# A change to a kernel

A Trainium2 kernel in raw Bass. Each change is traced through the code before it is run; then its result is given, and at the end why.

## The inputs

From the reference program:

~~~python
D_MODEL = 1024
BATCH = 1
SEQ = 2048
DEPTH = 1
ATTN_HEADS = 8
KV_HEADS = 2
Q_PER_KV = ATTN_HEADS // KV_HEADS
HEAD_DIM = 64
D_ATTN = ATTN_HEADS * HEAD_DIM
D_KV = KV_HEADS * HEAD_DIM
WINDOW = 128
BLOCK = 128
NUM_BUCKETS = 32
MAX_DISTANCE = 128
D_SSM = 512
SSM_GROUP = 16
N_SSM_GROUPS = D_SSM // SSM_GROUP
SSM_STATE = 64
N_DIRS = 2
N_BRANCHES = 2
EPS = 1e-6
NEG_INF = -1e30
D_IN = D_ATTN + 2 * D_KV + D_ATTN + 2 * D_SSM + N_BRANCHES * D_MODEL
SPLITS = (D_ATTN,
          D_ATTN + D_KV,
          D_ATTN + 2 * D_KV,
          2 * D_ATTN + 2 * D_KV,
          2 * D_ATTN + 2 * D_KV + D_SSM,
          2 * D_ATTN + 2 * D_KV + 2 * D_SSM)
D_MIX = D_MODEL
ATTN_HEADS_2 = 4
QK_NOPE_DIM = 128
QK_ROPE_DIM = 64
QK_HEAD_DIM = QK_NOPE_DIM + QK_ROPE_DIM
V_HEAD_DIM = 128
ATTN_WIDTH = ATTN_HEADS_2 * V_HEAD_DIM
Q_LORA_RANK = 256
KV_LORA_RANK = 128
ROPE_THETA = 10000.0
Q_BLOCK = 128
LRU_WIDTH = D_MIX - ATTN_WIDTH
LRU_HEADS = 4
CONV_WIDTH = 4
LRU_C = 8.0
def setup_inputs(seed=0):
    out = dict(first_inputs(seed))
    for name, value in second_inputs(seed + 1).items():
        if name != "x":
            out[name + "_2"] = value
    return out
def setup_inputs(seed=0):
    import zlib
    import numpy as np
    out = dict(_drawn_inputs(seed))
    spreads = {}
    factors = {'norm_gain': 5.748,
     'b_gate': 8.0,
     'attn_sink': 8.0,
     'ssm_a_re': 64.0,
     'ssm_a_im': 2.793,
     'ssm_log_dt': 2.903,
     'ssm_b_re': 3.746,
     'ssm_b_im': 3.616,
     'ssm_c_re': 3.399,
     'ssm_c_im': 3.391,
     'b_glu': 8.0,
     'norm1_g_2': 3.147,
     'q_a_norm_2': 7.001,
     'kv_a_norm_2': 4.613,
     'q_norm_2': 8.0,
     'k_norm_2': 8.0,
     'lru_ba_2': 28.549,
     'lru_bx_2': 20.953,
     'attn_out_norm_2': 11.848,
     'lru_out_norm_2': 11.089,
     'b_router_group_2': 17.292,
     'b_router_expert_2': 20.927,
     'conv_b_2': 2.756,
     'norm2_g_2': 4.729}
    for name, (base, spread) in spreads.items():
        noise = np.random.default_rng([zlib.crc32(name.encode()), seed]).standard_normal(out[name].shape)
        drawn = base * np.exp(spread * noise) if base else spread * noise
        out[name] = __import__('jax').numpy.asarray(drawn.astype(out[name].dtype))
    for name, factor in factors.items():
        out[name] = (out[name] * factor).astype(out[name].dtype)
    return out
~~~

## The kernel

This version passes the check below. Parts that the changes do not touch are left out, as marked.

~~~python
from contextlib import ExitStack
import numpy as np
import concourse.bass as bass
from concourse import mybir
F32 = mybir.dt.float32
I32 = mybir.dt.int32
U32 = mybir.dt.uint32
ALU = mybir.AluOpType
ACT = mybir.ActivationFunctionType
AX = mybir.AxisListType
ADD, SUB, MUL, MAX, MIN = ALU.add, ALU.subtract, ALU.mult, ALU.max, ALU.min
BYP = ALU.bypass
S, D, EPS = 2048, 1024, 1e-6
NT = S // 128
# ... lines 15 to 30 left out
    def inc(self, name, *event, by=1):
        self.count[name] = self.count.get(name, 0) + by
        if event:
            self.value[(name,) + event] = self.count[name]
        return self.sem(name), by
    def dma(self, name, *event):
        return self.inc(name, *event, by=16)
    def at(self, name, *event):
        if any(isinstance(x, int) and x < 0 for x in event):
            return self.sem(name), 0
        return self.sem(name), self.value[(name,) + event] if self.emits else 0
# ... lines 42 to 56 left out
        self.do, self.seen = engine, {}
    def wait_ge(self, sem, value):
        if value > self.seen.get(sem.name, 0):
            self.seen[sem.name] = value
            self.do.wait_ge(sem, value)
def build(nc, T, out):
    ctx = ExitStack()
    with ctx:
        K = Counts(nc, ctx)
        inc, dma, at, last = K.inc, K.dma, K.at, K.last
        arena = ctx.enter_context(nc.sbuf_tensor("arena", [128, 207 * 256], F32))
        pst = ctx.enter_context(nc.psum_tensor("pst", [128, 8, 512], F32))
        def reg(kb, *shape):
            o = int(round(kb * 256))
            n = 1
            for x in shape:
                n *= x
            assert o + n <= 207 * 256, (kb, shape)
            v = arena[:, o:o + n]
            if len(shape) == 2:
                v = v.rearrange("p (a b) -> p a b", a=shape[0])
            if len(shape) == 3:
                v = v.rearrange("p (a b c) -> p a b c", a=shape[0], b=shape[1])
            return v
# ... lines 81 to 94 left out
        def bank(i, n=512):
            return pst[:, i, 0:n]
        def bc(a, dim, shape):
            return a.unsqueeze(dim).to_broadcast(shape)
        def own(e, s):
            e.wait_ge(*last(s))
            return e.do
        def mm(t, o, pairs):
            for i, (l, r) in enumerate(pairs):
                x = t.do.matmul(o, l, r, start=(i == 0), stop=(i == len(pairs) - 1))
            return x
        def trs(t, pairs):
            for o, i in pairs:
                x = t.do.transpose(o, i, ident[0:i.shape[0], 0:i.shape[0]])
            return x
        def acopy(a, o, i, scale=None, bias=None):
            if scale is None and bias is None:
                return a.do.activation(o, i, ACT.Copy)
            return a.do.activation(o, i, ACT.Identity, bias=0.0 if bias is None else bias,
                                   scale=1.0 if scale is None else scale)
# ... lines 115 to 120 left out
        def tt(v, s, o, a, b, op, *event):
            own(v, s).tensor_tensor(o, a, b, op).then_inc(*inc(s, *event))
# ... lines 123 to 126 left out
        def sq_sum(a, s, junk, i, acc, *event):
            own(a, s).activation(junk, i, ACT.Square, accum_out=acc).then_inc(*inc(s, *event))
        SM = 192
        ident = reg(SM, 128)
        ones = reg(SM + 0.5, 128)
# ... lines 132 to 140 left out
        ss = cols[:, 16:32]
# ... lines 142 to 152 left out
        def po_const(p):
            p.do.memset(ident, 0.0).then_inc(*inc("const_po", "ident0"))
            p.do.memset(tri, 1.0).then_inc(*inc("const_po", "tri0"))
            p.do.memset(ones, 1.0).then_inc(*inc("const_po", "ones"))
# ... lines 157 to 172 left out
        def ac_norm(a):
            for j in range(4):
                a.wait_ge(*at(f"ld_x{j}", "x", j))
                for i in range(4 * j, 4 * j + 4):
                    jk = 4 + 2 * (i % 2)
                    sq_sum(a, "norm_ac", pst[:, jk:jk + 2, :], X[:, i, :], ss[:, i:i + 1], "sq", i)
                for k in range(0, 8, 2):
                    a.wait_ge(*at("ld_fg", "fgains"))
                    a.wait_ge(*at("norm_pe", "hT", j, k))
                    acopy(a, hT[:, k, j * 512:(j + 1) * 512], bank(k % 4),
                          scale=fgains[:, k:k + 1]).then_inc(*inc("norm_ac", "hT", j, k))
        def ve_norm(v):
            for j in range(4):
                v.wait_ge(*at("norm_ac", "sq", 4 * j + 3))
                rsqrt(v, "norm_ve", rin[:, 4 * j:4 * j + 4], ss[:, 4 * j:4 * j + 4], 1.0 / D, 4, "rin", j)
# ... lines 188 to 196 left out
        def te_norm(t):
            t.wait_ge(*at("const_po", "ident"))
            for j in range(4):
                t.wait_ge(*at("norm_ve", "xn", 4 * j + 3))
                for k in range(8):
                    b = k % 4
                    t.wait_ge(*(hT_evac(j, k - 4) if k >= 4 else hT_evac(j - 1, k + 4)))
                    trs(t, [(bank(b)[:, u * 128:(u + 1) * 128], X[:, 4 * j + u, k * 128:(k + 1) * 128])
# ... lines 205 to 209 left out
        def te_u(t):
# ... lines 211 to 214 left out
            t.wait_ge(*at("norm_ac", "sq", 15))
            for n in range(16):
# ... lines 217 to 219 left out
                mm(t, bank(b), [(hT[:, k, hf * 1024 + s:hf * 1024 + 1024:8], w3[:, k, :])
# ... lines 221 to 227 left out
            for g in range(0, G, 2):
                b = (g // 2) % 4
                t.wait_ge(*(at("u_ac", "Ug", g - 8) if g >= 8 else hT_evac(3, 4 + b)))
                trs(t, [(bank(b)[:, (2 * u + hf) * 128:(2 * u + hf + 1) * 128], Ust[:, hf, g + u, :])
                        for u in range(2) for hf in range(2)]).then_inc(*inc("u_pe", "Ug", g))
        def ac_u(a):
            for n in range(16):
                hf, s = n // 8, n % 8
                a.wait_ge(*at("u_pe", "Ust", n))
                acopy(a, Ust[:, hf, :, s * 16:s * 16 + 16],
# ... lines 238 to 246 left out
            for g in range(0, G, 2):
                a.wait_ge(*at("u_pe", "Ug", g))
                acopy(a, Ug[:, g:g + 2, :].rearrange("p a b -> p (a b)"),
# ... lines 250 to 257 left out
        def sp_bias(s):
            s.wait_ge(*at("norm_pe", "hT", 3, 7))
            s.do.dma_start(oh[0:33, :], T["onehot"]).then_inc(*dma("ld_par", "oh"))
            s.do.dma_start(tab[0:32, :], T["rel"]).then_inc(*dma("ld_par", "tab"))
            s.do.dma_start(nsk, T["sink"]).then_inc(*dma("ld_par", "nsk"))
# ... lines 263 to 267 left out
        def ve_bias(v):
            v.wait_ge(*at("norm_pe", "hT", 3, 7))
            v.do.memset(tab[32:33, :], -BIG).then_inc(*inc("bias_ve", "tab"))
            v.wait_ge(*at("ld_par", "nsk"))
            v.do.tensor_scalar(nsk, nsk, -1.0, None, MUL).then_inc(*inc("bias_ve", "nsk"))
        def te_bias_row(t):
            t.wait_ge(*at("ld_par", "nsk"))
            t.wait_ge(*at("bias_ve", "tab"))
            mm(t, bank(3)[0:8, :], [(tab[0:33, :], oh[0:33, :])]).then_inc(*inc("bias_pe", "brow"))
        def te_bias(t):
            t.wait_ge(*at("ld_bias", "biasR"))
            t.wait_ge(*at("bias_po", "rid"))
            for h in range(8):
                t.wait_ge(*at("bias_ac", "bias", h - 3))
                mm(t, bank(h % 3)[:, 0:384], [(rid, biasR[:, h, :])]).then_inc(*inc("bias_pe", "bias", h))
# ... lines 283 to 285 left out
        def ac_bias(a):
            for h in range(8):
                a.wait_ge(*at("bias_pe", "bias", h))
                acopy(a, biasB[:, h, :], bank(h % 3)[:, 0:384]).then_inc(*inc("bias_ac", "bias", h))
# ... lines 290 to 304 left out
        P_ = lambda i: prm[:, i, :]
# ... lines 306 to 331 left out
        def ve_prm(v):
# ... lines 333 to 355 left out
            sh, sq = P_(11), P_(12)
            v.wait_ge(*at("prm_ac", "sin4"))
            tt(v, q, s3, sq, sq, MUL)
# ... lines 359 to 365 left out
            abr, abi, wr = P_(16), P_(17), P_(18)
            tt(v, q, abr, ex, cs, MUL)
            tt(v, q, abi, ex, sn, MUL)
            tt(v, q, wr, V, ex, MUL)
            tt(v, q, wr, em, wr, SUB)
# ... lines 371 to 374 left out
            tt(v, q, s1, wr, are, MUL)
# ... lines 376 to 379 left out
            tt(v, q, s2, wr, aim, MUL)
# ... lines 381 to 422 left out
        def te_proj(t, n):
# ... lines 424 to 430 left out
            mm(t, bank(b), pairs).then_inc(*inc("proj_pe", "tile", n))
# ... lines 432 to 503 left out
        def sp_mat(s):
            for q4 in range(8):
                s.wait_ge(*at("prm_ve", "turns"))
                pw_stored(s, q4 - 1)
                s.do.dma_start(BC.rearrange("p a b c -> p (a b c)"), T["bc"][q4]).then_inc(*dma("ld_bc", "bc", q4))
# ... lines 509 to 538 left out
        def ve_lag(v, q4):
            q, o = "lag_ve", Hs[q4 % 2][:, :, 112:128]
            v.wait_ge(*at("ld_sgn", "dcol"))
            tt(v, q, dd, bc(ident[0:16, 0:16], 1, [16, 4, 16]), bc(dcol[0:16, 4 * q4:4 * q4 + 4], 2, [16, 4, 16]), MUL)
# ... lines 543 to 545 left out
        def ve_mat(v):
            q = "mat_ve"
            v.wait_ge(*at("prm_ve", "turns"))
            for q4 in range(8):
                c8_ = slice(8 * q4, 8 * q4 + 8)
                B1, B2, C1, C2 = (BC[:, k, :, :] for k in range(4))
                v.wait_ge(*at("ld_bc", "bc", q4))
# ... lines 553 to 556 left out
                cr, ci = bc(coef[:, 0, c8_], 2, [128, 8, 16]), bc(coef[:, 1, c8_], 2, [128, 8, 16])
# ... lines 558 to 568 left out
                for d in range(2):
# ... lines 570 to 577 left out
                    tt(v, q, x_, bc(ai, 3, sh_), bc(b2[:, ld, :], 2, sh_), MUL)
                    tt(v, q, o, bc(ar, 3, sh_), bc(b1[:, ld, :], 2, sh_), MUL)
# ... lines 580 to 584 left out
                    ar, ai = bc(ar, 3, sh_), bc(ai, 3, sh_)
                    k1, k2 = bc(C1[:, ld, :], 2, sh_), bc(C2[:, ld, :], 2, sh_)
# ... lines 587 to 597 left out
        def po_rot(p):
            q = "rot_po"
            p.wait_ge(*at("prm_ve", "turns"))
            for q2 in range(16):
# ... lines 602 to 605 left out
                for j in range(8):
                    n = 1 << j
                    uc = bc(Uj[:, 0, j, cl], 2, [128, 4, n])
                    us = bc(Uj[:, 1, j, cl], 2, [128, 4, n])
# ... lines 610 to 653 left out
        def te_s5_first(t, g):
# ... lines 655 to 658 left out
            trs(t, [(bank(1)[:, d * 128:(d + 1) * 128], BA[:, d, :]) for d in range(2)]
# ... lines 660 to 664 left out
        def ac_s5_first(a, g):
# ... lines 666 to 669 left out
            acopy(a, BPT[g % 2].rearrange("p d n -> p (d n)"), bank(1)[:, 0:256]).then_inc(*inc("s5_ac", "bp", g))
# ... lines 671 to 698 left out
        def ve_s5_gates(v, g):
# ... lines 700 to 703 left out
            for d in range(2):
                o = Gs[:, :, 0, 1:257] if d == 0 else Gs[:, :, 1, 255::-1]
                v.do.tensor_tensor(o, bc(Wst[:, d, :], 1, [128, 2, 256]), e[:, :, d, :], MUL
# ... lines 707 to 709 left out
        def te_s5_out(t, g):
# ... lines 711 to 714 left out
            mm(t, y_bank(g), [(Mq[g // 4 % 2][:, g % 4, :], Ug[:, g, :])] +
# ... lines 716 to 733 left out
        def late_tiles():
            made, acc, n = [], 0.0, PRE2
            for _ in range(4 * G + 1):
# ... lines 737 to 743 left out
                made.append(now)
            made[-1] += range(n, 16 * len(PARTS))
            return made
# ... lines 747 to 860 left out
        def te_glu(t):
# ... lines 862 to 864 left out
            for n in range(16):
# ... lines 866 to 872 left out
                mm(t, bank(4 + c), [(w3[:, k, m * 128:(m + 1) * 128], flat2(yT[k][:, 2 * c:2 * c + 2, :]))
# ... lines 874 to 913 left out
        def te_qkv(t):
# ... lines 915 to 917 left out
            for n in range(24):
# ... lines 919 to 923 left out
                if n < 16:
                    x = mm(t, qkv_bank(n), [(wq[:, k, m * 128:(m + 1) * 128], hT[:, k, us]) for k in range(8)])
                elif n < 20:
                    x = mm(t, qkv_bank(n), [(wkv_[:, k, 0:128], hT[:, k, us]) for k in range(8)])
                else:
                    for i in range(4 * u, 4 * u + 4):
                        x = mm(t, qkv_bank(n)[:, i % 4 * 128:(i % 4 + 1) * 128],
# ... lines 931 to 942 left out
        def ac_qkv(a):
            ac_mod(a)
            glu_done(a)
            for n in range(0, 24, 2):
# ... lines 947 to 950 left out
                acopy(a, o, i, scale=scale).then_inc(*inc("qkv_ac", "tile", n))
# ... lines 952 to 970 left out
        def sp_mod(s):
            glu_done(s)
            s.do.dma_start(ccol[:, 0:8], T["c"]).then_inc(*dma("ld_par", "c"))
# ... lines 974 to 981 left out
        def ac_mod(a):
            a.wait_ge(*at("ld_par", "c"))
# ... lines 984 to 1002 left out
        def te_mod(t, c):
# ... lines 1004 to 1006 left out
            if c // 2 in (2, 5):
                mm(t, bank(7), [(ones, m_)]).then_inc(*inc("mod_pe", "strip", c))
            else:
                for m in range(4):
                    x = t.do.matmul(bank(7)[:, m:m + 1], m_[:, m * 128:(m + 1) * 128], ones[:, 0:1], start=True,
# ... lines 1012 to 1104 left out
        def te_win_turn(t, j, u):
# ... lines 1106 to 1110 left out
            trs(t, [(bank(4 + x % 2)[:, i * 128:(i + 1) * 128], Pb[j % 4][:, i, u * 128:(u + 1) * 128])
                    for i in range(4)]).then_inc(*inc("win_pe", "PT", x))
        def any_win_turn(e, j, u):
# ... lines 1114 to 1120 left out
            else:
                acopy(e, PT[x % 4], bank(4 + x % 2)).then_inc(*inc("win_ac", "PT", x))
# ... lines 1123 to 1230 left out
        def te_br(t):
            win_done(t)
            for d in range(8):
                t.wait_ge(*at(f"ld_w{d % 2}", "w_br", d))
                for u in range(4):
                    us = slice(u * 512, (u + 1) * 512)
                    t.wait_ge(*(at("br_ve", "m1", d - 1, u) if d else br_bank_free(2 * u)))
                    mm(t, bank(2 * u), [(BW[d % 2][:, k, :], attnT[:, k, us]) for k in range(4)]
                       ).then_inc(*inc("br_pe", "attn", d, u))
                    t.wait_ge(*(at("br_ve", "m2", d - 1, u) if d else br_bank_free(2 * u + 1)))
                    mm(t, bank(2 * u + 1), [(BW[d % 2][:, 4 + k, :], ssmT[k][:, us]) for k in range(4)]
# ... lines 1242 to 1264 left out
        junk4 = reg(188, 1024)
        ss2, rin2 = cols[:, 144:160], cols[:, 160:176]
        WO = [reg(128, 8, 512), reg(144, 8, 512)]
        def h1_evac(i, hb):
            return at("out_ac" if hb else "out_ve", "h1", i, hb)
# ... lines 1270 to 1282 left out
        def te_out(t):
            br_done(t)
            for i in range(NT):
                for c in range(2):
# ... lines 1287 to 1289 left out
                    mm(t, bank(b), [(mgT(k)[:, i * 128:(i + 1) * 128], WO[c][:, k, :]) for k in range(8)]
# ... lines 1291 to 1293 left out
        def te_out_turn(t, j):
            t.wait_ge(*at("out_ve", "hn", j))
            for hb in range(2):
                b = 4 + 2 * (j % 2) + hb
                t.wait_ge(*h1_evac(j - 2, hb))
                trs(t, [(bank(b)[:, u * 128:(u + 1) * 128], hn[j % 2][:, (4 * hb + u) * 128:(4 * hb + u + 1) * 128])
                        for u in range(4)]).then_inc(*inc("out_pe", "h1", j, hb))
        def ve_out(v):
            q = "out_ve"
            br_done(v)
            for i in range(NT + 2):
# ... lines 1305 to 1321 left out
                if i < NT:
                    v.wait_ge(*at("out_ac", "ss", i))
                    rsqrt(v, q, rin[:, i:i + 1], ss[:, i:i + 1], 1.0 / D, 1)
# ... lines 1325 to 1332 left out
        def ac_out(a):
            q = "out_ac"
            br_done(a)
            for i in range(NT + 2):
                if i < NT:
                    a.wait_ge(*at("out_ve", "x1", i, 1))
                    sq_sum(a, q, junk4, x1[i % 2], ss[:, i:i + 1], "ss", i)
                if i >= 2:
# ... lines 1341 to 1343 left out
                    for u in range(4):
                        k = 4 + u
                        acopy(a, h1T(k)[:, j * 128:(j + 1) * 128], bank(5 + 2 * (j % 2))[:, u * 128:(u + 1) * 128],
                              scale=modc[:, 8 + k:9 + k], bias=modc[:, k:k + 1]
                              ).then_inc(*inc(q, *(["h1", j, 1] if u == 3 else [])))
                if i < NT:
                    a.wait_ge(*at("out_ve", "x2", i))
                    sq_sum(a, q, junk4, x1[i % 2], ss2[:, i:i + 1], "ss2", i)
        def h1_done(e):
            for hb in range(2):
                e.wait_ge(*h1_evac(NT - 1, hb))
# ... lines 1355 to 1423 left out
        def te_ll_project(t, n, g):
            hd, u = n // 4, n % 4
            t.wait_ge(*at(f"ld_w{hd % 2}", "w_lx", hd))
            for hb in range(2):
                t.wait_ge(*h1_evac(4 * u + 3, hb))
            t.wait_ge(*(at("ll_ac", "gl" if g else "xl", n - 1) if n else at("out_ve", "x1", NT - 2, g)))
            mm(t, bank(g), [(LX[hd % 2][:, k, 128 * g:128 * g + 128], h1T(k)[:, part(n)]) for k in range(8)]
               ).then_inc(*inc("ll_pe", "gl" if g else "xl", n))
        def te_ll_gates(t, n):
# ... lines 1433 to 1435 left out
            for g in range(2):
                t.wait_ge(*(at("ll_ac", "i" if g else "r", n - 1) if n else at("out_ve", "x1", NT - 1, g)))
                mm(t, bank(2 + g), [(lw[:, g, hd, :], xc[n % 2])]).then_inc(*inc("ll_pe", "i" if g else "r", n))
        def te_ll_sums(t, n):
            t.wait_ge(*at("ll_ac", "sq", n))
            t.wait_ge(*h1_evac(NT - 1, 1))
            for i in range(4):
                c = 4 * n + i
                x = t.do.matmul(bank(7)[:, c:c + 1], sqd[:, i * 128:(i + 1) * 128], ones[:, 0:1], start=True, stop=True)
            x.then_inc(*inc("ll_pe", "sums", n))
        def te_ll_lat(t, i):
            t.wait_ge(*at("ld_lat", "w_lat"))
            for hb in range(2):
                t.wait_ge(*h1_evac(i, hb))
            t.wait_ge(*(at("ll_ve", "raw", i - 2) if i >= 2 else h1_evac(NT - 2, i)))
            mm(t, bank(4 + i % 2)[:, 0:448], [(h1T(k)[:, i * 128:(i + 1) * 128], WL[:, k, :]) for k in range(8)]
# ... lines 1452 to 1458 left out
        def te_ll_turn(t, x):
# ... lines 1460 to 1462 left out
            trs(t, [(bank(6)[:, u * 128:(u + 1) * 128], LAT[:, (4 * j + u) % 8, m * 128:(m + 1) * 128])
                    for u in range(4)]).then_inc(*inc("ll_pe", "T", x))
        def any_ll_turn(e, x):
# ... lines 1466 to 1470 left out
            else:
                e.wait_ge(*at("ll_ve", "cos"))
                acopy(e, o, bank(6), scale=fgains[:, 16 + m:17 + m]).then_inc(*inc("ll_ac", "T", x))
# ... lines 1474 to 1491 left out
        def ac_ll_gates(a, n):
# ... lines 1493 to 1502 left out
            a.do.activation(mu, aa, ACT.Square).then_inc(*inc(q, "a2", n))
        def ac_ll(a):
# ... lines 1505 to 1507 left out
            for n in range(LJ + 1):
# ... lines 1509 to 1512 left out
                if n < LJ:
                    a.wait_ge(*at("ll_pe", "xl", n))
                    a.wait_ge(*at("ll_ve", "conv", n - 1))
                    acopy(a, xls[n % 2][:, 3:515], bank(0)).then_inc(*inc(q, "xl", n))
# ... lines 1517 to 1519 left out
                if n < LJ:
# ... lines 1521 to 1523 left out
                    a.wait_ge(*at(q, "sq", n - 3))
                    a.do.activation(gls[n % 3], bank(1), ACT.Gelu_apprx_tanh).then_inc(*inc(q, "gl", n))
                if n >= 1:
                    a.wait_ge(*at("ll_ve", "out", n - 1))
                    a.wait_ge(*at("ll_pe", "sums", n - 2))
                    a.do.activation(sqd, gls[(n - 1) % 3], ACT.Square).then_inc(*inc(q, "sq", n - 1))
# ... lines 1530 to 1538 left out
                if n < LJ:
                    a.wait_ge(*at("ll_ve", "raw", n))
                    c = n // 4 * 8 + n % 4
                    own(a, q).activation(ljunk, LAT[:, n % 8, 0:256], ACT.Square, scale=1.0 / 16,
                                         accum_out=ls[:, c:c + 1]).then_inc(*inc(q))
                    own(a, q).activation(ljunk[:, 0:128], LAT[:, n % 8, 256:384], ACT.Square, scale=128.0 ** -0.5,
# ... lines 1545 to 1630 left out
        def ve_ll_rope(v, j):
# ... lines 1632 to 1638 left out
            tt(v, q, kr4, kr4, bc(gkr, 1, [128, 4, 64]), MUL)
# ... lines 1640 to 1645 left out
        def ve_ll(v):
# ... lines 1647 to 1649 left out
            for n in range(LJ + 1):
# ... lines 1651 to 1666 left out
                if n == 2:
                    v.wait_ge(*at("ld_rope", "posc"))
                    own(v, q).tensor_copy(posf, posi).then_inc(*inc(q))
                    tt(v, q, an_, bc(posf, 2, [128, 16, 32]), bc(invf, 1, [128, 16, 32]), MUL)
# ... lines 1671 to 1687 left out
        def ve_ll_sums(v):
            v.wait_ge(*at("ll_pe", "sums", LJ - 1))
            own(v, "ll_ve").tensor_copy(lsq, bank(7)[:, 0:64]).then_inc(*inc("ll_ve", "sums"))
# ... lines 1691 to 1698 left out
        qn, kn = reg(64, 4, S), reg(0, 4, S)
# ... lines 1700 to 1711 left out
        def te_qk_project(t, i):
# ... lines 1713 to 1715 left out
            for c in range(2):
                t.wait_ge(*(at("qk_ve", "q", i - 1, c) if i else at("ll_ac", "gl", LJ - 1)))
                mm(t, bank(c)[:, 0:384], [(qlT[:, k, tk_], wqb[:, k, c * 384:(c + 1) * 384]) for k in range(2)]
                   ).then_inc(*inc("qk_pe", "q", i, c))
            for c in range(2):
                t.wait_ge(*(at("qk_ve", "v" if c else "k", i - 1) if i else at("ll_ac", "i", LJ - 1)))
                mm(t, bank(2 + c), [(kvT[:, tk_], wkv[:, c * 512:(c + 1) * 512])]).then_inc(*inc("qk_pe", "kv", i, c))
        def te_qk_turn(t, i):
            t.wait_ge(*at("qk_ve", "kt", i))
            t.wait_ge(*(at("qk_ac", "qn", i - 1) if i else at("ll_ve", "raw", NT - 1)))
            trs(t, [(bank(4)[:, h * 128:(h + 1) * 128], qt[:, 4 * (i % 2) + h, 0:128]) for h in range(4)]
                ).then_inc(*inc("qk_pe", "qn", i))
            t.wait_ge(*at("qk_ac", "kn", i - 1))
            trs(t, [(bank(6)[:, h * 128:(h + 1) * 128], kt[:, 4 * (i % 2) + h, :]) for h in range(4)]
                ).then_inc(*inc("qk_pe", "kn", i))
        def te_qk_rotated(t, i):
            t.wait_ge(*at("qk_po", "rq", i))
            t.wait_ge(*(at("qk_ve", "rT", i - 2) if i >= 2 else at("ll_ve", "sums")))
            trs(t, [(bank(5 + 2 * (i % 2))[:, c * 128:(c + 1) * 128], rq[:, i % 2, c * 128:(c + 1) * 128])
# ... lines 1735 to 1745 left out
        def ve_qk_evac(v, i):
            v.wait_ge(*at("qk_pe", "qn", i - 2))
# ... lines 1748 to 1761 left out
        def ve_qk_norm(v, i):
# ... lines 1763 to 1766 left out
            v.do.tensor_tensor(qt[:, half(i), :], qt[:, half(i), :], bc(r10[:, c:c + 4], 2, [128, 4, 192]), MUL
                               ).then_inc(*inc(q, "qt", i))
            v.do.tensor_tensor(kt[:, half(i), :], kt[:, half(i), :], bc(r10[:, c + 4:c + 8], 2, [128, 4, 128]), MUL
                               ).then_inc(*inc(q, "kt", i))
        def ve_qk_rotated(v, i):
            tk_ = slice(i * 128, (i + 1) * 128)
            b6 = bank(5 + 2 * (i % 2)).rearrange("p (a b) -> p a b", a=4)
            v.wait_ge(*at("qk_pe", "r", i))
            v.do.tensor_copy(kr_[:, :, tk_], b6[:, 2:4, :]).then_inc(*inc("qk_ve"))
            v.do.tensor_copy(qr[:, :, tk_], b6[:, 0:2, :]).then_inc(*inc("qk_ve", "rT", i))
# ... lines 1777 to 1789 left out
        def ac_qk_squares(a, i):
            q, c0 = "qk_ac", 8 * (i % 2)
            for h in range(8):
# ... lines 1793 to 1796 left out
                a.do.activation(junk[h % 2][:, 0:n], src, ACT.Square, accum_out=s10[:, c0 + h:c0 + h + 1]
# ... lines 1798 to 1805 left out
        def ac_qk_out(a, i):
            tk_ = slice(i * 128, (i + 1) * 128)
            a.wait_ge(*at("prm_ve", "qk_gain"))
            a.wait_ge(*at("qk_pe", "qn", i))
            acopy(a, qn[:, :, tk_], bank(4).rearrange("p (a b) -> p a b", a=4), scale=fgains[:, 19:20]
                  ).then_inc(*inc("qk_ac", "qn", i))
            a.wait_ge(*at("qk_pe", "kn", i))
            acopy(a, kn[:, :, tk_], bank(6).rearrange("p (a b) -> p a b", a=4), scale=fgains[:, 20:21]
# ... lines 1814 to 1823 left out
        def po_qk(p):
# ... lines 1825 to 1830 left out
            for i in range(NT):
                u, c = i % 2, 8 * (i % 2)
                p.wait_ge(*at("qk_ve", "qt", i))
                tt(p, q, qt[:, half(i), 128:192], qt[:, half(i), 128:192], bc(gqr, 1, [128, 4, 64]), MUL)
                s4, c4 = bc(sn_[:, i, :], 1, [128, 4, 32]), bc(cs_[:, i, :], 1, [128, 4, 32])
                xa, xb = qt[:, half(i), 128:160], qt[:, half(i), 160:192]
                own(p, q)
                p.do.tensor_tensor(rt[:, 0, :, 0:32], xa, s4, MUL).then_inc(*inc(q))
                p.do.tensor_tensor(rt[:, 0, :, 32:64], xb, s4, MUL).then_inc(*inc(q))
# ... lines 1840 to 1847 left out
                p.do.tensor_tensor(rqv[:, u, 1, :, :], bc(KR[:, i, :], 1, [128, 4, 64]),
                                   bc(r10[:, c + 4:c + 8], 2, [128, 4, 64]), MUL).then_inc(*inc(q, "rq", i))
# ... lines 1850 to 1920 left out
        def te_mla_score(t, n):
# ... lines 1922 to 1928 left out
            for x in range(2):
                t.do.matmul(o[x], qn[:, 2 * hp + x, tk_], kn[:, 2 * hp + x, ks], start=True, stop=False)
# ... lines 1931 to 1934 left out
        def ve_mla_score(v, n):
# ... lines 1936 to 1939 left out
            if c == i // 4:
                db = two[:, :, i % 4 * 128:i % 4 * 128 + 128]
                v.wait_ge(*at("mla_po", "cm"))
                v.do.tensor_tensor(db, db, bc(cm, 1, [128, 2, 128]), ADD).then_inc(*inc("mla_ve"))
# ... lines 1944 to 1948 left out
            if ends_row(n) and c:
# ... lines 1950 to 1953 left out
                tt(v, q, ff[:, r % 4, :, 0:c + 1], m, bc(mrow[:, r % 4, :], 2, [128, 2, c + 1]), SUB, "gap", r)
# ... lines 1955 to 1969 left out
        def ve_mla_factor(v, r):
# ... lines 1971 to 1983 left out
            tt(v, q, f, f, bc(d, 2, [128, 2, c]), MUL, "f", r)
        def te_mla_turn(t, n):
# ... lines 1986 to 1997 left out
            trs(t, pairs).then_inc(*inc("mla_pe", "PT", n))
        def any_mla_turn(e, n):
# ... lines 2000 to 2004 left out
            copy = vcopy if n % 2 else acopy
# ... lines 2006 to 2021 left out
        def any_mla_out(e, g, x):
            hp, p = MJOBS[g]
            e.wait_ge(*at("mla_pe", "PV", TURN_AT[g, x, p]))
            o, i = qn[:, 2 * hp + x, p * 256:p * 256 + 256], bank(6 + x)[:, 0:256]
            if x:
                acopy(e, o, i).then_inc(*inc("mla_ac", "O", g))
# ... lines 2028 to 2088 left out
            c, k = n // 8, n % 8
            v.wait_ge(*at(f"ld_w{c}", "w_out2"))
            w = WO2[c][:, k, :]
            v.do.scalar_tensor_tensor(out=w, in0=w, scalar=fgains[:, 21 + k:22 + k],
                                      in1=gate1[:, c * 512:c * 512 + 512], op0=MUL, op1=MUL
                                      ).then_inc(*inc("mix_ve", "w", c, k))
        x3 = [reg(40, 1024), reg(44, 1024)]
# ... lines 2096 to 2107 stand in the diff
            s.do.dma_start(wr.rearrange("p a b -> p (a b)"), T["w_rt"]).then_inc(*dma("ld_par", "w_rt"))
            s.do.dma_start(brb, T["b_rt"]).then_inc(*dma("ld_par", "b_rt"))
            for i in range(NT):
                s.wait_ge(*at("o2_ve", "x3", i - 2, 1))
                s.wait_ge(*at(f"st_x2{i % 2}", "x2", i))
                s.do.dma_start(xt2[i % 2], x2d[i]).then_inc(*dma(f"ld_xt{i % 2}", "x2", i))
                if i >= 1:
                    sp_o2_store(s, i - 1)
            sp_o2_store(s, NT - 1)
        def sp_o2_store(s, i):
            s.wait_ge(*at("o2_ve", "x3", i, 1))
            s.do.dma_start(out[i * 128:(i + 1) * 128, :], x3t(i)).then_inc(*dma(f"st_out{i % 2}", "x3", i))
            s.wait_ge(*at("o2_ve", "xn", i))
            s.do.dma_start(h2d[i * 128:(i + 1) * 128, :], xn[i % 2]).then_inc(*dma(f"st_h2{i % 2}", "h2", i))
# ... lines 2122 to 2133 stand in the diff
                        t.wait_ge(*at("mix_ve", "w", c, 7))
                        t.wait_ge(*at("o2_ve", "x3", i - 1, c))
                        mm(t, bank(2 * c), [(qn[:, k, tk_], WO2[c][:, k, :]) for k in range(4)])
                    t.wait_ge(*at("ld_mL", "mL", 3))
                    for c in range(2):
                        mm(t, bank(2 * c + 1), [(mL[k][:, tk_], WO2[c][:, 4 + k, :]) for k in range(4)]
                           ).then_inc(*inc("o2_pe", "x3", i, c))
                    if i == 0:
# ... lines 2142 to 2147 stand in the diff
                    for hb in range(2):
                        t.wait_ge(*at("o2_ac", "xnT", j - 1, hb))
# ... lines 2150 to 2164 stand in the diff
            own(v, q).tensor_copy(oss[:, four], bank(7)[:, four]).then_inc(*inc(q, "sums", b))
            rsqrt(v, q, orr[:, four], oss[:, four], 1.0 / 512, 4, "ra", b)
        def ve_o2(v):
# ... lines 2168 to 2174 stand in the diff
                        v.wait_ge(*at("o2_ac", "ss", i - 2))
                    for c in range(2):
                        sl_ = slice(c * 512, (c + 1) * 512)
                        x_ = x3t(i)[:, sl_]
                        v.wait_ge(*at("o2_pe", "x3", i, c))
                        v.wait_ge(*at(f"ld_xt{i % 2}", "x2", i))
                        v.do.scalar_tensor_tensor(out=x_, in0=bank(2 * c + 1), scalar=lsq[:, 16 + i:17 + i],
                                                  in1=xt2[i % 2][:, sl_], op0=MUL, op1=ADD).then_inc(*inc(q))
                        v.wait_ge(*at(q, "ra", i // 4))
                        stt(v, q, x_, bank(2 * c), orr[:, i:i + 1], x_, MUL, ADD, "x3", i, c)
                    v.wait_ge(*at("o2_ac", "ss", i))
                    rsqrt(v, q, rin[:, i:i + 1], ss[:, i:i + 1], 1.0 / D, 1)
                    v.wait_ge(*at("o2_pe", "xnT", i - 2, 1))
                    v.wait_ge(*at(f"st_h2{i % 2}", "h2", i - 2))
# ... lines 2189 to 2236 stand in the diff
        e8_ = reg(97.5, 16, 8)
        em_ = reg(98, 16, 8)
        ei = reg(98.5, 16, 8)
        gid = reg(99, 16)
        t16, u16 = reg(99.25, 16), reg(99.5, 16)
        gp = reg(99.75, 16)
# ... lines 2243 to 2271 left out
        def po_rt(p):
            mla_done(p)
            p.wait_ge(*at("mla_pe", "PV", len(TURNS) - 1))
            p.do.iota(io128, [[1, 128]], base=0, channel_multiplier=0, allow_small_or_imprecise_dtypes=True
                      ).then_inc(*inc("rt_po"))
            p.do.iota(tokS, [[128, 16]], base=-S, channel_multiplier=1, allow_small_or_imprecise_dtypes=True
                      ).then_inc(*inc("rt_po"))
# ... lines 2279 to 2285 stand in the diff
            t.wait_ge(*at("o2_ve", "sums", min(3, b + 2)))
            t.wait_ge(*at("rt_ve", "row", b - 1))
            t.do.matmul(bank(7)[:, 128:256], tri, both[:, batch(b), :].rearrange("p a b -> p (a b)"), start=True,
                        stop=False)
            t.do.matmul(bank(7)[:, 128:256], ones, cum[:, batch(b), :].rearrange("p a b -> p (a b)"), start=False,
# ... lines 2291 to 2297 stand in the diff
            trs(t, [(bank(6)[0:1, 0:128], bcol[:, 1:2])]).then_inc(*inc("rt_pe", "bE"))
            t.wait_ge(*at("o2_ac", "xnT", NT - 1, 1))
            for n in range(32):
                k, i = n // 16, n % 16
                t.wait_ge(*at("rt_ve", "Rv", k))
                x = t.do.matmul(bank(4)[:, 0:128], OHr[:, k, i, :], Rv[:, n, :, :].rearrange("p a b -> p (a b)"),
                                start=(n == 0), stop=(n == 31))
            x.then_inc(*inc("rt_pe", "idT"))
        def ac_rt(a, b):
            a.wait_ge(*at("rt_ve", "sc16", b))
            a.do.activation(sc16[:, batch(b), :], sc16[:, batch(b), :], ACT.Exp).then_inc(*inc("rt_ac"))
            a.wait_ge(*at("rt_ve", "gap", b))
# ... lines 2310 to 2316 stand in the diff
                own(v, q).memset(g8, -3.0e38).then_inc(*inc(q))
                own(v, q).memset(cum[:, 0:1, :], 0.0).then_inc(*inc(q))
            own(v, q).tensor_copy(g8[:, f, 0:4], lg[:, f, 0:4]).then_inc(*inc(q, "g8", b))
            v.wait_ge(*at(q, "g8", b))
            for i in range(4 * b, 4 * b + 4):
                v.do.max(gm[:, i, :], g8[:, i, :]).then_inc(*inc(q))
            for i in range(4 * b, 4 * b + 4):
                own(v, q).max_index(gi[:, i, :].bitcast(U32), gm[:, i, :], g8[:, i, :]).then_inc(*inc(q))
            tt(v, q, sc16[:, f, :], lg[:, f, 0:4], bc(gm[:, f, 0], 2, [128, 4, 4]), SUB, "sc16", b)
            own(v, q).tensor_copy(gid[:, f], gi[:, f, 0].bitcast(U32)).then_inc(*inc(q))
            tt(v, q, gh, bc(gid[:, f], 2, [128, 4, 4]), bc(io128[:, 0:4], 1, [128, 4, 4]), ALU.is_equal)
            tt(v, q, ge, lg[:, f, 4:36].rearrange("p t (g e) -> p t g e", g=4), bc(gh, 3, [128, 4, 4, 8]), MUL)
# ... lines 2329 to 2340 left out
            tt(v, q, OH[:, :, f, :], bc(eid[:, :, f], 3, [128, 2, 4, 32]),
               bc(bc(io128[:, 0:32], 1, [128, 4, 32]), 1, [128, 2, 4, 32]), ALU.is_equal)
# ... lines 2343 to 2345 left out
        def ve_rt_weights(v, b):
            q, f = "rt_ve", batch(b)
            v.wait_ge(*at("rt_ac", "exp", b))
            own(v, q).tensor_reduce(gp[:, f], sc16[:, f, :], AX.X, ADD).then_inc(*inc(q))
            ts(v, q, u16[:, f], t16[:, f], 1.0, None, ADD, BYP)
            tt(v, q, u16[:, f], u16[:, f], gp[:, f], MUL)
            own(v, q).reciprocal(tw[:, 0, f], u16[:, f]).then_inc(*inc(q))
            tt(v, q, tw[:, 1, f], tw[:, 0, f], t16[:, f], MUL, "tw", b)
        def ve_rt_rows(v, b):
# ... lines 2355 to 2363 left out
            tt(v, q, tv[:, :, f], bc(tokS[:, f], 1, [128, 2, 4]), row[:, :, f], SUB, "row", b)
# ... lines 2365 to 2369 left out
        def ve_rt(v):
# ... lines 2371 to 2389 left out
            ve_rt_weights(v, 3)
# ... lines 2391 to 2393 left out
            tt(v, q, w32, oh, bc(pst_, 1, [128, 32, 32]), MUL)
            own(v, q).tensor_reduce(flat(rank), w32, AX.X, ADD).then_inc(*inc(q))
            tt(v, q, blk, blk, rank, ADD)
            for k in range(2):
                kk = slice(16 * k, 16 * k + 16)
                tt(v, q, big[:, kk, :], bc(blk[:, k, :], 2, [128, 16, 64]), bc(io128[:, 0:64], 1, [128, 16, 64]),
                   ALU.is_equal)
                tt(v, q, Rv[:, kk, 0, :], big[:, kk, :], bc(tv[:, k, :], 2, [128, 16, 64]), MUL)
                tt(v, q, Rv[:, kk, 1, :], big[:, kk, :], bc(tw[:, k, :], 2, [128, 16, 64]), MUL, "Rv", k)
# ... lines 2403 to 2406 left out
        def rt_done(e):
            e.wait_ge(*at("rt_ve", "idT"))
            e.wait_ge(*at("o2_ac", "xnT", NT - 1, 1))
# ... lines 2410 to 2434 left out
        def te_moe_turn(t, b):
            t.wait_ge(*at(f"moe_xr{b % 3}", "xr", b))
            for hb in range(2):
                t.wait_ge(*at("moe_ac", "xT", b - 1, hb))
                trs(t, [(bank(hb)[:, u * 128:(u + 1) * 128], xr[b % 3][:, (4 * hb + u) * 128:(4 * hb + u + 1) * 128])
                        for u in range(4)]).then_inc(*inc("moe_pe", "turn", b, hb))
        def ac_moe_turn(a, b):
            a.wait_ge(*at("moe_pe", "up", b - 2))
            for hb in range(2):
                a.wait_ge(*at("moe_pe", "turn", b, hb))
                for u in range(4):
                    k = 4 * hb + u
                    acopy(a, xT[b % 2][:, k, :], bank(hb)[:, u * 128:(u + 1) * 128], scale=modc[:, 24 + k:25 + k],
                          bias=modc[:, 16 + k:17 + k]
                          ).then_inc(*inc("moe_ac", *(["xT", b, hb] if u == 3 else [])))
        def te_moe_up(t, b):
# ... lines 2451 to 2454 left out
            mm(t, bank(2 + b % 2), [(xT[b % 2][:, k, :], w3[:, k, :]) for k in range(8)]
# ... lines 2456 to 2468 left out
        def te_moe_hidden(t, b):
            t.wait_ge(*at("moe_ve", "hid", b))
            t.wait_ge(*at("moe_ve", "hT", b - 1))
            trs(t, [(bank(4)[:, u * 128:(u + 1) * 128], hh[b % 2][:, u * 128:(u + 1) * 128]) for u in range(2)]
                ).then_inc(*inc("moe_pe", "hT", b))
        def te_moe_down(t, b):
            w3 = WX[b % 3][:, 4096:6144].rearrange("p (k n) -> p k n", k=2)
            t.wait_ge(*at("moe_ve", "hT", b))
            for c in range(2):
                t.wait_ge(*at("moe_ve", "y", b - 1, c))
                mm(t, bank(5 + c), [(hTt[b % 2][:, k, :], w3[:, k, c * 512:(c + 1) * 512]) for k in range(2)]
# ... lines 2480 to 2651 left out
def lay(x, norm_gain, w_in, b_gate, attn_sink, rel_bias_table, ssm_a_re, ssm_a_im, ssm_log_dt, ssm_b_re, ssm_b_im,
# ... lines 2653 to 2698 left out
    o["bc"] = np.stack([st(B[0], B[1]), st(B[1], B[0]), st(C[0], C[1]), st(C[1], C[0])], 2)
    o["bc"] = o["bc"].reshape(8, 4, 128, 4, 32).transpose(0, 2, 3, 1, 4).reshape(8, 128, 512)
# ... lines 2701 to 2735 left out
    o["b_rt"] = rep(np.concatenate([b_router_group_2[0], b_router_expert_2[0]]))
# ... lines 2737 to 2752 left out
~~~

## The check

Each version is built for the chip and then run in the instruction-level simulator with its race detector on. The run must end, and the outputs must be finite and agree with the reference within bounds. A version can fail by a data race, a semaphore race, a deadlock, NaN or inf, wrong values, a read of memory that it has not written, or a refusal by the build. The simulator fills memory that was never written with NaN and refuses most reads of bytes that still belong to an earlier tile. The race detector takes semaphore waits and drains, with what follows from them, as order. Queue order serves between TensorE's matmuls and transposes, except in the row-tile case below; on another engine it does not order a compute instruction's write after an earlier compute instruction's read, whatever the distance. It also counts as data races, when nothing orders them, two engines on one PSUM bank and 32-partition quadrant, reads included; two matmuls from different row tiles of one tiling mode into one bank and quadrant; and two Pool instructions in which different Q7 cores both read or both write the same 16 partitions, the cores being counted from each operand's start partition. A wait on an engine's compute instruction covers its earlier compute instructions. Most reads of SBUF or PSUM bytes last written under another tensor's name are refused, padding included.

## Change 1, to the kernel above

~~~diff
--- before.py
+++ after.py
@@ -2096,12 +2096,14 @@
         x3t = lambda i: x3[i % 2]
         xt2 = [reg(160, 1024), reg(164, 1024)]
         xn = [reg(168 + 4 * i, 1024) for i in range(2)]
-        xnT = [reg(120 + 4 * i, 8, 128) for i in range(2)]
+        xnT4 = [reg(120, 4, 512), reg(56, 4, 512)]
+        LT = reg(118, 512)
+        sq1 = [reg(188 + 0.5 * i, 128) for i in range(4)]
         wr = reg(184, 8, 36)
         brb = reg(185.25, 36)
         lg = reg(185.5, 16, 36)
-        junk4 = reg(188, 1024)
-        sqb = [reg(48 + 2 * i, 4, 128) for i in range(4)]
+        sqb = [reg(48 + 2 * i, 4, 128) for i in range(2)]
+        junk4 = reg(52, 1024)
         orr, oss = cols[:, 64:80], cols[:, 48:64]
         def sp_o2(s):
             mla_done(s)
@@ -2122,12 +2124,38 @@
         def te_o2_sums(t, b):
             t.wait_ge(*at("rt_ve", "row", b - 3))
             for i in range(4 * b, 4 * b + 4):
-                t.wait_ge(*at("o2_ac", "sq", i))
-                x = mm(t, bank(7)[:, i:i + 1], [(sqb[i % 4][:, k, :], ones[:, 0:1]) for k in range(4)])
+                t.wait_ge(*at("o2_po", "sq", i))
+                x = t.do.matmul(bank(7)[:, i:i + 1], sq1[i % 4], ones[:, 0:1], start=True, stop=True)
             x.then_inc(*inc("o2_pe", "sums", b))
+        def te_o2_logits(t, b):
+            t.wait_ge(*at("o2_ac", "xnT", 4 * b + 3, 1))
+            t.wait_ge(*at("ld_par", "b_rt"))
+            t.wait_ge(*at("o2_ve", "lg", b - 1))
+            for k in range(8):
+                o = t.do.matmul(bank(6)[64 * (k % 2):64 * (k % 2) + 36, :], wr[:, k, :], xnT4[k // 4][:, k % 4, :],
+                                start=(k < 2), stop=(k >= 6))
+            o.then_inc(*inc("o2_pe", "logits", b))
+        def te_o2_logits_turn(t, b):
+            t.wait_ge(*at("o2_ac", "LT", b))
+            trs(t, [(bank(6)[:, u * 128:(u + 1) * 128], LT[:, u * 128:(u + 1) * 128]) for u in range(4)]
+                ).then_inc(*inc("o2_pe", "lg", b))
+        def ac_o2_logits(a, b):
+            q = "o2_ac"
+            a.wait_ge(*at("o2_pe", "logits", b))
+            a.wait_ge(*at("rt_po", "made"))
+            a.wait_ge(*at("o2_pe", "lg", b - 1))
+            acopy(a, LT[0:36, :], bank(6)[0:36, :]).then_inc(*inc(q))
+            acopy(a, LT[64:100, :], bank(6)[64:100, :]).then_inc(*inc(q, "LT", b))
+        def ve_o2_logits(v, b):
+            q = "o2_ve"
+            b6, o = bank(6).rearrange("p (a n) -> p a n", a=4), lg[:, 4 * b:4 * b + 4, :]
+            v.wait_ge(*at("o2_pe", "lg", b))
+            v.wait_ge(*at("ld_par", "b_rt"))
+            tt(v, q, o, b6[:, :, 0:36], bc(brb, 1, [128, 4, 36]), ADD)
+            tt(v, q, o, o, b6[:, :, 64:100], ADD, "lg", b)
         def te_o2(t):
             mla_done(t)
-            for i in range(NT + 2):
+            for i in range(NT + 3):
                 if i < NT:
                     tk_ = slice(i * 128, (i + 1) * 128)
                     for c in range(2):
@@ -2142,6 +2170,10 @@
                         te_o2_sums(t, 0)
                     if i % 4 == 2 and i < 12:
                         te_o2_sums(t, i // 4 + 1)
+                if i in (5, 9, 13, 17):
+                    te_o2_logits(t, i // 4 - 1)
+                if i in (6, 10, 14, 18):
+                    te_o2_logits_turn(t, i // 4 - 1)
                 if 1 <= i <= NT:
                     j = i - 1
                     t.wait_ge(*at("o2_ve", "xn", j))
@@ -2150,15 +2182,8 @@
                         trs(t, [(bank(4 + hb)[:, u * 128:(u + 1) * 128],
                                  xn[j % 2][:, (4 * hb + u) * 128:(4 * hb + u + 1) * 128]) for u in range(4)]
                             ).then_inc(*inc("o2_pe", "xnT", j, hb))
-                if i >= 2:
-                    j = i - 2
-                    t.wait_ge(*at("o2_ac", "xnT", j, 1))
-                    t.wait_ge(*at("ld_par", "b_rt"))
-                    t.wait_ge(*at("o2_ve", "lg", j - 1))
-                    mm(t, bank(6)[:, 0:36], [(xnT[j % 2][:, k, :], wr[:, k, :]) for k in range(8)]
-                       ).then_inc(*inc("o2_pe", "lg", j))
-                if i in (7, 11, 15):
-                    te_rt_ranks(t, i // 4 - 1)
+                if i in (8, 12, 16):
+                    te_rt_ranks(t, i // 4 - 2)
         def ve_o2_sums(v, b):
             q, four = "o2_ve", slice(4 * b, 4 * b + 4)
             v.wait_ge(*at("o2_pe", "sums", b))
@@ -2168,7 +2193,7 @@
             q = "o2_ve"
             mla_done(v)
             ve_o2_sums(v, 0)
-            for i in range(NT + 2):
+            for i in range(NT + 3):
                 if i < NT:
                     if i >= 2:
                         v.wait_ge(*at(f"st_out{i % 2}", "x3", i - 2))
@@ -2189,48 +2214,55 @@
                     ts(v, q, xn[i % 2], x3t(i), rin[:, i:i + 1], None, MUL, BYP, "xn", i)
                     if i % 4 == 2 and i < 12:
                         ve_o2_sums(v, i // 4 + 1)
-                if i >= 2:
-                    j = i - 2
-                    v.wait_ge(*at("o2_pe", "lg", j))
-                    v.wait_ge(*at("ld_par", "b_rt"))
-                    v.do.tensor_tensor(lg[:, j, :], bank(6)[:, 0:36], brb, ADD).then_inc(*inc(q, "lg", j))
-                if i in (5, 9, 13, 17):
+                if i in (6, 10, 14, 18):
+                    ve_o2_logits(v, i // 4 - 1)
                     ve_rt_pick(v, i // 4 - 1)
-                if i in (7, 11, 15):
-                    ve_rt_weights(v, i // 4 - 1)
                 if i in (8, 12, 16):
+                    ve_rt_weights(v, i // 4 - 2)
+                if i in (9, 13, 17):
                     ve_rt_rows(v, i // 4 - 2)
         def ac_o2_squares(a, b):
             for i in range(4 * b, 4 * b + 4):
-                if b:
-                    a.wait_ge(*at("o2_pe", "sums", b - 1))
-                a.do.activation(sqb[i % 4], qn[:, :, i * 128:(i + 1) * 128], ACT.Square).then_inc(*inc("o2_ac", "sq", i))
+                a.wait_ge(*at("o2_po", "sq", i - 2))
+                a.do.activation(sqb[i % 2], qn[:, :, i * 128:(i + 1) * 128], ACT.Square).then_inc(*inc("o2_ac", "sq", i))
+        def po_o2(p):
+            q = "o2_po"
+            for i in range(NT):
+                p.wait_ge(*at("o2_ac", "sq", i))
+                p.wait_ge(*at("o2_pe", "sums", i // 4 - 1))
+                s4, o = sqb[i % 2], sq1[i % 4]
+                p.do.tensor_tensor(s4[:, 0:2, :], s4[:, 0:2, :], s4[:, 2:4, :], ADD).then_inc(*inc(q))
+                own(p, q).tensor_tensor(o, s4[:, 0, :], s4[:, 1, :], ADD).then_inc(*inc(q, "sq", i))
         def ac_o2(a):
             q = "o2_ac"
             mla_done(a)
             a.wait_ge(*at("mla_pe", "PV", len(TURNS) - 1))
             ac_o2_squares(a, 0)
-            for i in range(NT + 1):
+            for i in range(NT + 2):
                 if i % 4 == 1 and i < 12:
                     ac_o2_squares(a, i // 4 + 1)
-                if i in (6, 10, 14):
+                if i in (7, 11, 15):
                     ac_rt(a, i // 4 - 1)
+                if i == 17:
+                    ac_o2_logits(a, 3)
                 if i < NT:
                     a.wait_ge(*at("o2_ve", "x3", i, 1))
                     sq_sum(a, q, junk4, x3t(i), ss[:, i:i + 1], "ss", i)
-                if i >= 1:
+                if i in (5, 9, 13):
+                    ac_o2_logits(a, i // 4 - 1)
+                if 1 <= i <= NT:
                     j = i - 1
-                    a.wait_ge(*at("o2_pe", "lg", j - 2))
+                    a.wait_ge(*at("o2_pe", "logits", j // 4 - 1))
                     for hb in range(2):
                         a.wait_ge(*at("o2_pe", "xnT", j, hb))
                         for u in range(4):
                             k = 4 * hb + u
-                            acopy(a, xnT[j % 2][:, k, :], bank(4 + hb)[:, u * 128:(u + 1) * 128],
+                            acopy(a, xnT4[hb][:, u, j % 4 * 128:j % 4 * 128 + 128], bank(4 + hb)[:, u * 128:(u + 1) * 128],
                                   scale=modc[:, 24 + k:25 + k], bias=modc[:, 16 + k:17 + k]
                                   ).then_inc(*inc(q, *(["xnT", j, hb] if u == 3 else [])))
         def o2_done(e):
-            e.wait_ge(*at("o2_pe", "lg", NT - 1))
-            e.wait_ge(*at("o2_ve", "lg", NT - 1))
+            e.wait_ge(*at("o2_pe", "lg", 3))
+            e.wait_ge(*at("o2_ve", "lg", 3))
         g8 = reg(96, 16, 8)
         gm = reg(96.5, 16, 8)
         gi = reg(97, 16, 8)
@@ -2279,7 +2311,9 @@
             p.do.iota(bcol[:, 0:1], [[0, 1]], base=0, channel_multiplier=128, allow_small_or_imprecise_dtypes=True
                       ).then_inc(*inc("rt_po"))
             p.do.iota(rowS, [[0, 1]], base=S, channel_multiplier=1, allow_small_or_imprecise_dtypes=True
-                      ).then_inc(*inc("rt_po", "made"))
+                      ).then_inc(*inc("rt_po"))
+            p.do.memset(LT, 0.0).then_inc(*inc("rt_po", "made"))
+            po_o2(p)
         def te_rt_ranks(t, b):
             t.wait_ge(*at("rt_ve", "cum", b))
             t.wait_ge(*at("const_po", "tri"))
@@ -2291,7 +2325,7 @@
                         stop=True).then_inc(*inc("rt_pe", "ranks", b))
         def te_rt(t):
             t.wait_ge(*at("rt_ve", "cum", 3))
-            t.wait_ge(*at("o2_ve", "lg", NT - 1))
+            t.wait_ge(*at("o2_ve", "lg", 3))
             t.do.matmul(bank(6)[:, 0:32], ones, cum[:, 16, :], start=True, stop=True).then_inc(*inc("rt_pe", "count"))
             te_rt_ranks(t, 3)
             t.wait_ge(*at("rt_ve", "owner"))
@@ -2310,7 +2344,7 @@
             a.do.activation(t16[:, batch(b)], t16[:, batch(b)], ACT.Exp).then_inc(*inc("rt_ac", "exp", b))
         def ve_rt_pick(v, b):
             q, f = "rt_ve", batch(b)
-            o2_ready = at("o2_ve", "lg", 4 * b + 3)
+            o2_ready = at("o2_ve", "lg", b)
             v.wait_ge(*at("rt_po", "made"))
             v.wait_ge(*o2_ready)
             if b == 0:
~~~

### Trace

1. Hunks in order.
- 2096: `xnT` becomes `xnT4` (120 KB and 56 KB). New `LT` at 118 and `sq1` at 188. `sqb` goes from four slots to two, and `junk4` moves from 188 to 52.
- 2122: sums read `sq1` with one matmul each. New functions handle logits, their copy to `LT`, the turn through bank 6, and the bias add.
- 2122 to 2168: trip counts become NT+3. Logits run at 5, 9, 13, 17, turns at 6, 10, 14, 18, and ranks at 8, 12, 16. The per-tile logits go.
- 2189: pick at 6, 10, 14, 18; weights at 8, 12, 16; rows at 9, 13, 17. Squares are halved on Pool under semaphore `o2_po`. The Act loop runs NT+2 trips.
- 2279: Pool memsets `LT`, then runs `po_o2`.
- 2291, 2310: waits on `lg` use batch numbers.

2. Space.
- `LT` is 512 words, 118 to 120. `xnT4[0]` is 2048 words, 120 to 128. `xnT4[1]` is 56 to 64, and `qn` starts at 64.
- `sqb` takes 48 to 52 and `junk4` 52 to 56, bytes that old `sqb[2:4]` held. `x3` ends at 48.
- `sq1` is 188 to 190, inside the old `junk4`. `lg` ends at 187.75.
- Printed neighbours do not overlap. Whether an omitted tile or early load lives in 56 to 64 or 118 to 120 is in left-out lines.

3. Is the logits matmul legal? Stationary `wr[:, k, :]` is [128,36], moving is [128,512], and the output is 36 partitions by 512 fp32, exactly one bank. Outputs start at partition 0 for even k and 64 for odd k. Both use all 128 rows, so there is no pair of row tiles. Column tiles may share a bank.

4. Do the two groups in bank 6 clear each other? `start=(k < 2)` sets the flag at k=0 and k=1. The Trainium skill's PSUM page says that the clear covers the bank times the quadrants written: k=0 clears quadrants 0 and 1, k=1 clears 2 and 3. Neither touches the other's bits. Even k then accumulates 0,2,4,6 and odd k 1,3,5,7. `stop=(k >= 6)` ends both.

5. Does the layout give the right numbers? Act writes `xnT4[hb][:, u, j % 4 * 128...]` with k = 4*hb+u; the matmul reads `xnT4[k // 4][:, k % 4, :]`, the same slice. Column block j%4 is a tile of 128 tokens. The turn sends `LT` block u to bank columns u*128, and `b6[:, :, 0:36]` plus `b6[:, :, 64:100]` lands in `lg[:, 4*b+u]`. Both halves and the bias are added once. Each Vector add has a single PSUM input.

6. Does the turn read unwritten rows? Act writes `LT[0:36]` and `LT[64:100]`; the transpose reads all 128. `p.do.memset(LT, 0.0)` fills the rest, and Act waits for `made`, so the memset comes first. Rows 36 to 63 and 100 to 127 stay zero. The transpose meets no NaN.

7. Bank 6 handoffs for b=0: TE `logits` 0, Act waits for it and reads, `LT` 0; TE waits for that and transposes, `lg` 0; Vector waits and reads. For b=1, TE waits on `at("o2_ve", "lg", b - 1)`. Act overwrites `LT` only after `o2_pe lg b-1`. Access is exclusive throughout. `te_rt` reuses bank 6 after `o2_ve lg 3`.

8. Can Act overwrite `xnT4` while TE reads? For j=4..7 it waits on `logits` j//4-1 = 0, whose increment is on the k=7 matmul; PE completes in order. For j=12..15 it waits on 2. The read in batch 0 waits for `xnT` 3 hb 1, the last copy of the batch.

9. Pool pair, i=0: waits Act sq 0, adds halves in place, `own` waits, writes `sq1[0]`, sq 0. Act sq 2 reuses `sqb[0]` after `o2_po` sq 0. At i=4 Pool waits `sums` 0 before `sq1[0]`; at i=12 it waits `sums` 2. Operands all start at partition 0, SBUF only, so each Q7 core keeps to its own rows. The same four squares are summed as in the old four-step matmul, in another order.

10. Deadlock, first trips. TE 0 sums 0 needs Pool sq 0..3, which need Act squares 0 and Pool only. Act 1 emits squares 1; Pool 4 needs sums 0. TE 2 emits sums 1. Act 5 squares 2 need Pool 8, which needs sums 1. TE 5 logits 0 needs Act 4's `xnT` 3. Act 5 takes ss 5, then logits 0, then `xnT` 4. TE 6 does sums 2, then turn 0; Vector 6 reads it and picks. Act 7 runs `ac_rt(0)` after that pick, and ss 7 follows, which Vector 7 wants only later.

11. Middle trips. TE 8 ranks 0 needs `cum` 0 and Vector sums 2, both of Vector 6. Vector 8 weights need Act 7's exp. Vector 9 rows need ranks 0. TE 10 sums 3 waits `row` 0 of Vector 9, which needs TE only up to trip 9. Act 9 squares 3: Act sq 14 needs Pool 12, which needs sums 2 of TE 6. No cycle.

12. Last trips. Act 16 copies `xnT` 15; TE 17 logits 3; Act 17 `ac_o2_logits(a, 3)`; TE 18 turn; Vector 18 `lg` 3 and pick 3. Vector 17 rows 2 needs ranks 2 of TE 16. Act's range of 18 includes trip 17, and `1 <= i <= NT` keeps j at most 15.

13. Bank 7. Could a sums write meet a Vector read? Sums 1 at TE 2 follows `x3` 1, issued after Vector sums 0; sums 2 at TE 6 follows `x3` 5. Ranks 0 waits sums 2; sums 3 waits `row` 0; ranks 1 waits sums 3 and `row` 0; ranks 2 waits `row` 1; ranks 3 waits `row` 2. Each read closes before the next write.

14. Removed waits. The old Act wait on `lg` j-2 guarded `xnT` slots and is replaced by `logits`. The per-tile TE waits go with their matmuls. `wr` and `brb` are still guarded by `b_rt`, the cumulative count of `ld_par`. `junk4` has only Act as user, and `sq_sum` waits its own semaphore.

15. Later users of the moved bytes: after Vector's `lg` 3, logits 3, the `LT` reads and sums 3 are all finished, so work behind `o2_done` is ordered. First writes to 118 and 188 by Pool follow `mla_done(p)` and the last `PV`. What `mla_done` contains is left out.

16. Weighing: no printed line yields a fault. The riskiest new access is the full-height transpose of `LT` and its bank 6 sharing, closed by the memset behind `made` and by the `LT` and `lg` waits. The residual risk is an omitted tenant of 56 to 64 or 118 to 120, which would give a race. The forecast is a pass.

Verdict before the run: it passes the check (chance of passing: 82 in 100).

### Result

The version failed with a data race.

~~~text
RaceCondition: Single-core race (core 0)
READ(arena) without proper synchronization with prior op WRITE(arena) which is Activation instruction #686, but this READ is only synchronized with Activation instructions through #681.
Prior Instruction I-18491 : ACT Activation wait:S[s_out_ac]>=33 out=[dt.float32@arena_set+13312:[[52992, 128], [1, 1024]], dt.float32@arena_set+52374:[[52992, 128], [1, 1]]] in=[dt.float32@arena_set+44032:[[52992, 128], [1, 1024]], 0, 1, 0] func=ActivationFunctionType.Square  update:S[s_out_ac]++1
Current Instruction I-3590 :  PE Matmult out=[dt.float32@pst_set:[[4096, 128], [1, 512]]] in=[dt.float32@arena_set+33792:[[52992, 128], [1, 512]], dt.float32@arena_set+13312:[[52992, 128], [1, 128]]] start_tensor_calc=False stop_tensor_calc=False tile_size=(128, 128) tile_position=(0, 0) 
~~~

## Trying a fix

The Act write on `s_out_ac` is a `sq_sum` of `ac_out`, filling 1024 words at 13312, 52 KB. By count (two increments in trips 0 and 1, six later), a wait for 33 is the "ss2" square of trip 6. The PE read takes `WO[0]`, k=2, at 33792 (132 KB), and 128 words at 13312: likely `mgT(2)`, i=8, its definition being left out. Its waits reach only #681, the "ss" square.

`ac_out` finds `junk4` through its closure when emitted. The later binding `junk4 = reg(52, 1024)` therefore moves its scratch too, from 188 onto live data; formerly both bindings named 188. A wait would still leave `mgT` overwritten, so the new scratch needs its own name. No other printed tile is rebound to a different address.

~~~diff
--- before.py
+++ after.py
@@ -2104,5 +2104,5 @@
         lg = reg(185.5, 16, 36)
         sqb = [reg(48 + 2 * i, 4, 128) for i in range(2)]
-        junk4 = reg(52, 1024)
+        o2_junk = reg(52, 1024)
         orr, oss = cols[:, 64:80], cols[:, 48:64]
         def sp_o2(s):
@@ -2248,5 +2248,5 @@
                 if i < NT:
                     a.wait_ge(*at("o2_ve", "x3", i, 1))
-                    sq_sum(a, q, junk4, x3t(i), ss[:, i:i + 1], "ss", i)
+                    sq_sum(a, q, o2_junk, x3t(i), ss[:, i:i + 1], "ss", i)
                 if i in (5, 9, 13):
                     ac_o2_logits(a, i // 4 - 1)
~~~

With one binding left among the printed lines, `junk4` is 188 again for both squares of `ac_out`, as before the change, while `ac_o2` alone writes 52 to 56, bytes held by the old `sqb[2:4]`. No count or wait moves. What remains is a fault the first one hid: an unprinted tenant of 56 to 64 or 118 to 120, or an unprinted clash with the name `o2_junk`, `LT` or `sq1`. A pass is the likelier outcome. Chance of passing: 80 in 100.

The patched version passed the check.

The run confirms that a separate name for the scratch at 52 KB clears the race and that it hid no second fault the check finds; the patched version was not run on a chip. That the overwritten tile is `mgT(2)` at i=8 stays likely, since its definition is left out. The patch cures the fault and gives up no part of the change. Renaming the binding at 188 and both uses in `ac_out` should serve as well, provided that no left-out line reads `junk4`; that version was not run.

## Why change 1 failed

A nested Python function looks up an enclosing name when it is called, and calls follow the definitions: `ve_o2` calls `ve_rt_pick`, defined later. The call of `ac_out` is left out, but its square at 52 KB in the message shows that it too ran after the second binding. Before the change the equal addresses protected `ac_out`. A chip would be harmed: by the code, scratch squares overwrite what is likely an operand of the output projection, and a wait would only order the damage. The chip is not run.

The trace in hindsight. Step 2 failed first. It set `junk4` at 52 to 56 against tiles of the same phase only, and took for granted that the new binding served only `ac_o2`. Step 14 repeated this: "`junk4` has only Act as user". Among the printed lines Act is the only writer, but `ac_out` uses it twice per tile, in the "ss" and "ss2" squares. Step 15 put the first Pool writes to 118 and 188 after the earlier phases, but never asked the same of the writes to 52. Step 16 then named the wrong residual risk, an omitted tenant of 56 to 64 or 118 to 120; the bytes at fault were 52 to 56, which step 2 had taken as free.

The printed code showed two assignments to one name inside `build`, and functions that are called only after later definitions exist. Tracing `ac_out` with 52 KB would have put an unplanned write into the output phase, while `te_out` still reads `mgT(k)`. The definition of `mgT` is left out, so the overlap itself could only be suspected. The trace named no second fault, and the patched version showed none.

To carry over. When a change gives a reused Python name a new buffer, find every nested function that reads the name and check when it is called: one called after the new binding uses the new address too, even if it emits an earlier phase, and the bytes there must be free in that phase.
